# Hybrid sequence model: gated recurrence, two attention kinds, gated feed-forward

A Trainium2 kernel in raw Bass, and a series of changes to it. Each change is traced through the code, then its result is given.

The sync queue streams weight blocks from DRAM into a four-slot ring. ACT and the vector engine split each block into a high and a low part, and the tensor engine multiplies it against activations split the same way. Results land in PSUM banks, are evacuated by ACT or the vector engine, and most intermediates share one SBUF buffer, `work`, whose units are reused phase by phase. The Pool engine handles side DMAs, memsets and part of the elementwise work. Ordering between engines, and between most of one engine's own dependent instructions, comes from hand-placed semaphore counts.

## The inputs

The reference program's inputs, by name, type and shape:

~~~text
x: float32 [1, 256, 1024]
mix_norm_pre: float32 [1, 1024]
mix_norm_post: float32 [1, 1024]
w_in: float32 [1, 1024, 7696]
conv_a_w: float32 [1, 4, 1280]
conv_a_b: float32 [1, 1280]
w_rg_a: float32 [1, 16, 80, 80]
b_rg_a: float32 [1, 1280]
w_rg_x: float32 [1, 16, 80, 80]
b_rg_x: float32 [1, 1280]
lru_lambda: float32 [1, 1280]
b_forget: float32 [1, 16]
b_merge: float32 [1, 2, 1024]
w_proj_a: float32 [1, 1280, 1024]
w_proj_b: float32 [1, 1024, 1024]
w_out: float32 [1, 1024, 1024]
ffn_norm_pre: float32 [1, 1024]
ffn_norm_post: float32 [1, 1024]
w_up: float32 [1, 1024, 6144]
conv_f_w: float32 [1, 3, 6144]
conv_f_b: float32 [1, 6144]
w_down: float32 [1, 3072, 1024]
norm_mix_2: float32 [2, 1024]
norm_ffn_2: float32 [2, 1024]
hgrn_w_in_2: float32 [1, 1024, 4096]
hgrn_lb_logits_2: float32 [2, 1024]
hgrn_out_norm_2: float32 [1, 1024]
hgrn_w_out_2: float32 [1, 1024, 1024]
moba_w_in_2: float32 [1, 1024, 3072]
moba_w_out_2: float32 [1, 1024, 1024]
rel_bias_table_2: float32 [32, 8]
ffn_w13_2: float32 [2, 1024, 5632]
ffn_w2_2: float32 [2, 2816, 1024]
final_norm_2: float32 [1024]
~~~

## The kernel

This version passes the check below. Parts that the changes do not touch are left out, as marked.

~~~python
from contextlib import ExitStack
import concourse.bass as bass
from concourse import mybir
F32 = mybir.dt.float32
F32R = mybir.dt.float32r
I32 = mybir.dt.int32
ACT = mybir.ActivationFunctionType
ALU = mybir.AluOpType
AX = mybir.AxisListType
P = 128
S = 256
D = 1024
C = D // P
D_RNN = 1280
R = D_RNN // P
RNN_BLOCK = 80
H_FOX, DH_FOX = 16, 64
H_MOBA, DH_MOBA = 8, 128
BUCKETS = 32
F1 = 3 * D // P
F2 = 2816 // P
EPS = 1e-6
LRU_C = 8.0
NEG = -1.0e30
BLK = 8
RING = 4
BANKS = 4
HI_AHEAD, LO_AHEAD = 4, 3
PHASES = [("xa", R, R), ("v", C, C), ("gates", 8, 0), ("ga", R, R), ("qk", 2 * C, 2 * C), ("sa", C, C), ("sb", C, C),
# ... lines 30 to 33 left out
PART, TILE = {}, {}
# ... lines 35 to 38 left out
PARTS, TILES = _p, _t
GATE_IN = [[0, 1], [0, 1, 2], [1, 2, 3], [2, 3, 4], [3, 4]]
GATE_PARTS = [[0, 1, 2], [3, 4]]
COLS, NCOL = {}, 0
for _name, _n in [("mix_pre", C), ("mix_post", C), ("conv_w", 4 * R), ("conv_b", R), ("b_a", R), ("b_x", R),
                  ("lam", R), ("b_merge", 2 * C), ("ffn_pre", C), ("ffn_post", C), ("fconv_w", 3 * 2 * F1),
                  ("fconv_b", 2 * F1), ("norm_mix", 2 * C), ("norm_ffn", 2 * C), ("lb", 2 * C), ("out_norm", C),
                  ("final", C), ("b_forget", 1)]:
    COLS[_name] = NCOL
    NCOL += _n
EXT = 3 * P
LEVELS = 8
UNITS = 82
def build(nc, stream, par_d, x_d, wf_d, table_d, onehot_d, ident_d, mask_d, lmask_d, out_d):
    scr = nc.dram_tensor("bias_rows", [H_MOBA, P, EXT], F32, kind="Internal")
    with ExitStack() as ctx:
        def sb(name, shape, dt=F32):
            return ctx.enter_context(nc.sbuf_tensor(name, shape, dt))
        def sem(name):
            return ctx.enter_context(nc.semaphore(name))
        raw = sb("raw", [P, RING, BLK * P])
        w_hi = sb("w_hi", [P, RING, BLK * P], F32R)
        w_lo = sb("w_lo", [P, RING, BLK * P], F32R)
        h_hi = sb("h_hi", [P, C, S], F32R)
        h_lo = sb("h_lo", [P, C, S], F32R)
        u_hi = sb("u_hi", [P, F1, S], F32R)
        u_lo = sb("u_lo", [P, F1, S], F32R)
        F = sb("work", [P, UNITS, S])
# ... lines 67 to 77 left out
        bank = [ctx.enter_context(nc.psum_tensor(f"bank{i}", [P, 512], F32)) for i in range(8)]
        def flat(ap):
            return ap.rearrange("p u t -> p (u t)")
        X = F[:, 52:60, :]
        RSTD = F[:, 81, :]
        SQT, ACC, SQL = F[:, 24, :], F[:, 25, :], F[:, 26, :]
        M = F[:, 12:20, :]
        SQ, HT = F[:, 60:68, :], F[:, 32:40, :]
        ext = flat(F[0:H_MOBA, 60:62, :])[:, 0:EXT]
        onehot = flat(F[0:BUCKETS, 44:46, :])[:, 0:EXT]
        table = F[0:BUCKETS, 46, 0:H_MOBA]
        XA, GA, XC = F[:, 0:10, :], F[:, 0:10, :], F[:, 10:20, :]
        QZ = [F[:, 20:28, :], F[:, 52:60, :]]
        K, V = F[:, 28:36, :], F[:, 36:44, :]
        WF_HI, WF_LO = (u[:, 2 * R + 2, 0:C * H_FOX] for u in (u_hi, u_lo))
        CUM_TWO, EYE_R = u_hi[:, 2 * R, :], u_hi[:, 2 * R + 1, 0:H_FOX]
        CUM_HI, CUM_LO = u_hi[0:H_FOX, 2 * R, :], u_hi[32:32 + H_FOX, 2 * R, :]
        SGA, SGB = F[:, 44:52, :], F[:, 52:60, :]
        RG, IG, ASQ = F[:, 60:70, :], F[:, 70:80, :], F[:, 48:50, :]
        PRA, PRB = F[:, 70:78, :], F[:, 0:8, :]
        UB, YB, GB, PB, GR = F[:, 0:4, :], F[:, 4:8, :], F[:, 8:10, :], F[:, 10:12, :], F[:, 0:2, :]
        FG, CUM, KK, QS = F[:, 0:8, :], F[:, 8:16, :], F[:, 16:24, :], F[:, 24:32, :]
        INP, OG = F[:, 32:40, :], F[:, 40:48, :]
        LM = flat(F[:, 48:52, :]).bitcast(I32).rearrange("p (l t) -> p l t", l=LEVELS)
        EB = [F[:, 0:8, :], F[:, 60:68, :]]
        PD = F[:, 68:76, :].rearrange("p u (z t) -> p (u z) t", z=2)
        PX = F[:, 76:80, :].rearrange("p u (z t) -> p (u z) t", z=2)
        ONES_ROW = F[:, 80, :]
        OC, OH = F[:, 8:16, :], F[:, 16:24, :]
        MQ, MK, MV = F[:, 0:8, :], F[:, 8:16, :], F[:, 32:40, :]
        BIAS = flat(F[:, 68:80, :]).rearrange("p (h e) -> p h e", h=H_MOBA)
        def col(name, c=0):
            return par[:, COLS[name] + c:COLS[name] + c + 1]
        def dcol(name, e):
            return par[:, bass.ds(e + COLS[name], 1)]
        D_SP, D_NSP, D_LB, D_1LB, D_T, D_E, D_EPS = 0, 10, 20, 28, 36, 46, 63
        touch = der[:, 62:63]
        RCOL = der[:, 64:66]
        landed = [sem(f"part_landed{i}") for i in range(RING)]
        hi_ready, lo_ready = sem("hi_ready"), sem("lo_ready")
        part_done, evacuated = sem("part_done"), sem("evacuated")
        x_in = [sem(f"x_half_in{i}") for i in range(2)]
        par_in, wf_in, tab_in, cst_in, x_back, lm_in, bias_in = (
            sem(n) for n in ("par_in", "wf_in", "table_in", "const_in", "x_back", "lmask_in", "bias_in"))
        ext_out, out_done = sem("bias_rows_out"), sem("out_done")
        ones_ready = sem("ones_ready")
        sq_ready, stat_done, rms_ready, rstd_ready = (
            sem(n) for n in ("square_ready", "stat_done", "rms_ready", "rstd_ready"))
        ht_ready, hh_ready, hl_ready, x_ready = sem("h_ready"), sem("h_hi_ready"), sem("h_lo_ready"), sem("x_ready")
        post_t, post_pool = sem("post_scaled"), sem("post_scaled_by_pool")
        ext_mm, ext_ready = sem("bias_rows_made"), sem("bias_rows_ready")
        act_step, dve_step, pool_step = sem("act_step"), sem("dve_step"), sem("pool_step")
        der_ready, sp_ln, lb_exp = sem("derived_ready"), sem("softplus_ln"), sem("lb_exp")
        f_mm, f_ln, cum_ready, cumt_mm, cumt_ready, cum_split, cum_zero, cum_eye, qz_zero = (
            sem(n) for n in ("f_mm", "f_ln", "cum_ready", "cum_t_mm", "cum_t_ready", "cum_split", "cum_zeroed", "head_rows",
                             "queries_zeroed"))
        tap_done, taps_done, xch_ready, xcl_ready = (
            sem(n) for n in ("tap_done", "taps_done", "xc_hi_ready", "xc_lo_ready"))
        gates_evac, ix_done, tanh_done, decay_done, gain_done, root_done, scan_done, ya_done, yah, yal = (
            sem(n) for n in ("gates_evac", "ix_done", "tanh_done", "decay_done", "gain_done", "root_done",
                             "scan_done", "ya_done", "ya_hi_ready", "ya_lo_ready"))
        s_mm, s_evac, mx_done, negmax, exp_done, rsum_done, p_ready, pt_mm, pt_copied, pv_mm, y_hi, y_lo = (
            sem(n) for n in ("scores_mm", "scores_evac", "max_done", "negmax_ready", "exp_done", "rsum_ready",
                             "probs_ready", "probs_t_mm", "probs_t_copied", "pv_mm", "y_hi_ready", "y_lo_ready"))
        merged, mh, ml = sem("merged"), sem("merged_hi"), sem("merged_lo")
# ... lines 143 to 161 left out
        def lin(i, m, c):
            return c if isinstance(i, int) else i * m + c
        class Chain:
            def __init__(self, eng, s):
                self.eng, self.s, self.n = eng, s, 0
            def wait(self, ins):
                ins.then_inc(self.s, 1)
                self.n += 1
                self.eng.wait_ge(self.s, self.n)
        NORMS = {n: i for i, n in enumerate(["mix", "post", "ffn", "post2", "n0", "o", "f0", "n1", "f1", "final"])}
        X_SRC = {"ffn": (x_ready, 0), "n0": (x_ready, C), "f0": (x_ready, 2 * C), "n1": (evacuated, TILE["down1"]),
                 "f1": (evacuated, TILE["mo"]), "final": (evacuated, TILE["down2"])}
        PAIR_SUMS = ["mix", "ffn", "n0"]
        POOL_SUMS = ["post", "post2", "o", "f0", "n1", "f1", "final"]
        LAST_BY_ACT = ["post", "post2", "final"]
        NEXT = {"mix": "mix_pre", "ffn": "ffn_pre", "n0": "norm_mix", "f0": "norm_ffn", "n1": "norm_mix",
                "f1": "norm_ffn"}
        GAIN0 = {"mix": 0, "ffn": 0, "n0": 0, "f0": 0, "n1": C, "f1": C}
        SCANS = {}
        for t in range(R):
            SCANS.setdefault(H_FOX + 5 + (2 * t + 1) // 3, []).append(t)
        H_COUNT = {n: 8 * i for i, n in enumerate(["mix", "ffn", "n0", "f0", "n1", "f1"])}
# ... lines 184 to 192 left out
            def load(i, c):
                sp.wait_ge(lo_ready, lin(i, RING, c) - RING + 1)
                src = (stream[bass.ds(lin(i, RING, c), 1), :, :].rearrange("o p f -> p (o f)")
                       if not isinstance(i, int) else stream[c])
                sp.dma_start(raw[:, c % RING, :], src).then_inc(landed[c % RING], 16)
# ... lines 198 to 203 left out
        def _(act):
            A = nc.scalar.activation
            def hi(i, m, c):
                if isinstance(i, int) and c >= PARTS:
                    return
                slot = c % RING
                act.wait_ge(landed[slot], lin(i, 16 * m // RING, 16 * (c // RING + 1)))
                A(w_hi[:, slot, :], raw[:, slot, :], ACT.Copy).then_inc(hi_ready, 1)
            def multiplied(c, i=0, m=0):
                act.wait_ge(part_done, lin(i, m, c + 1))
            def out_of(t):
                return bank[t % BANKS][:, 0:S]
            def rms(norm, columns=False):
                act.wait_ge(stat_done, NORMS[norm] + 1)
                A(RSTD, bank[4][:, 0:S], ACT.Sqrt, scale=1.0 / D, bias=der[:, D_EPS:D_EPS + 1]).then_inc(rms_ready, 1)
                if columns:
                    A(RCOL, bank[4][:, S:S + 2], ACT.Sqrt, scale=1.0 / D,
                      bias=der[:, D_EPS:D_EPS + 1]).then_inc(col_rms, 1)
            def split(norm, c):
                if norm == "mix":
                    act.wait_ge(x_in[2 * c // C], 16)
                else:
                    act.wait_ge(X_SRC[norm][0], X_SRC[norm][1] + c + 1)
                A(h_hi[:, c, :], X[:, c, :], ACT.Copy, scale=col(NEXT[norm], GAIN0[norm] + c)).then_inc(hh_ready, 1)
                if norm in ("ffn", "n0"):
                    A(SQ[:, c, :], X[:, c, :], ACT.Square).then_inc(sq_ready, 1)
# ... lines 230 to 241 left out
            for p in range(R // 2):
# ... lines 243 to 251 left out
                if p == 0:
                    act.wait_ge(ext_mm, 1)
                    A(ext, bank[5][0:H_MOBA, 0:EXT], ACT.Copy).then_inc(ext_ready, 1)
                for t in pair:
                    if p >= 1:
                        act.wait_ge(taps_done, t - 1)
                        A(u_hi[:, t - 2, :], XC[:, t - 2, :], ACT.Copy).then_inc(xch_ready, 1)
            for t in (R - 2, R - 1):
                act.wait_ge(taps_done, t + 1)
                A(u_hi[:, t, :], XC[:, t, :], ACT.Copy).then_inc(xch_ready, 1)
            def exponentials():
                act.wait_ge(f_normed, 1)
# ... lines 264 to 274 left out
            def logarithms():
                act.wait_ge(act_step, 5)
                A(az, az, ACT.Ln, bias=1.0).then_inc(f_ln, 1)
                A(der[:, D_SP:D_SP + R], e_lam, ACT.Ln, bias=1.0).then_inc(sp_ln, 1)
            lam, e_lam = par[:, COLS["lam"]:COLS["lam"] + R], der[:, D_T:D_T + R]
            z, az = att_s[0:H_FOX, 0, 0:S], att_s[0:H_FOX, 1, 0:S]
            def token_pair(name, n, dst, scale):
                multiplied(PART[name] + n + 1)
                for tok in range(2):
                    src = out_of(TILE[name] + n + tok)
                    A(dst[:, 4 * tok + n // 2, :], src, ACT.Copy, scale=scale[:, tok:tok + 1]).then_inc(evacuated, 1)
                for j in range(2):
                    hi(0, 0, PART[name] + n + j + HI_AHEAD)
            act.wait_ge(col_ready, 1)
            for n in range(0, C, 2):
                token_pair("v", n, V, RCOL)
                if n == 2:
                    exponentials()
                if n == 4:
                    logarithms()
                    A(touch, touch, ACT.Sigmoid)
            act.wait_ge(ext_out, 16)
            for n in range(8):
                multiplied(PART["gates"] + n)
                m, g = n // 4, n // 2 % 2
                for j, o in enumerate(GATE_PARTS[n % 2]):
                    src = bank[4 + 2 * (n % 2) + j // 2][:, j % 2 * S:j % 2 * S + S]
                    dst, b = (IG, "b_x") if m == 0 else (RG, "b_a")
                    A(dst[:, 5 * g + o, :], src, ACT.Sigmoid, bias=col(b, 5 * g + o)).then_inc(gates_evac, 1)
                hi(0, 0, PART["gates"] + n + HI_AHEAD)
            act.wait_ge(der_ready, 4)
            def lru_decay(t):
                act.wait_ge(ix_done, t + 1)
                act.wait_ge(gates_evac, R + t + 1)
                A(XC[:, t, :], RG[:, t, :], ACT.Tanh, scale=der[:, D_SP + t:D_SP + t + 1]).then_inc(tanh_done, 1)
                act.wait_ge(tanh_done, t + 1)
                A(RG[:, t, :], RG[:, t, :], ACT.Exp, scale=der[:, D_NSP + t:D_NSP + t + 1]).then_inc(decay_done, 1)
            for t in range(R):
                lru_decay(t)
                multiplied(PART["ga"] + t)
                A(GA[:, t, :], out_of(TILE["ga"] + t), ACT.Copy).then_inc(evacuated, 1)
                hi(0, 0, PART["ga"] + t + HI_AHEAD)
            def lru_gelu():
                act.wait_ge(ga_normed, R)
                A(GA, GA, ACT.Gelu_apprx_tanh).then_inc(gelu_done, 1)
            def lru_root():
                act.wait_ge(gain_done, R)
                A(XC, XC, ACT.Sqrt).then_inc(root_done, 1)
            def lru_out(t):
                act.wait_ge(ya_done, t + 1)
                A(u_hi[:, R + t, :], GA[:, t, :], ACT.Copy).then_inc(yah, 1)
            def exps(n):
                b = n % 2
                act.wait_ge(negmax, n + 1)
                for j, (a, e) in enumerate([(0, P), (P, EXT)]):
                    A(att_s[:, b, a:e], att_s[:, b, a:e], ACT.Exp, bias=stat_s[:, b, 2 + j:3 + j],
                      accum_out=stat_s[:, b, 4 + j:5 + j]).then_inc(exp_done, 1)
            def copy_pt(n):
                act.wait_ge(pt_mm, n + 1)
                if n >= 2:
                    act.wait_ge(pv_mm, n - 1)
                A(att_pt[:, n % 2, :], bank[6][:, 0:EXT], ACT.Copy).then_inc(pt_copied, 1)
            def head_out(n, t):
                act.wait_ge(pv_mm, n + 1)
                A(u_hi[:, t, :], bank[7][:, 0:S], ACT.Copy).then_inc(y_hi, 1)
            def merge_gate(n):
                act.wait_ge(evacuated, TILE["sa"] + n + 1)
                dst = (SGA if n < C else SGB)[:, n % C, :]
                A(dst, dst, ACT.Sigmoid, bias=col("b_merge", n)).then_inc(sg_ready, 1)
# ... lines 344 to 372 left out
            for t in range(C):
# ... lines 374 to 376 left out
                if t == C - 1:
                    A(SQL, out_of(TILE["wo"] + t), ACT.Square).then_inc(last_sq, 1)
                A(M[:, t, :], out_of(TILE["wo"] + t), ACT.Copy).then_inc(evacuated, 1)
                if t == C - 1:
                    rms("post")
# ... lines 382 to 530 left out
        def _(dve):
            v = nc.vector
            chain = Chain(dve, dve_step)
            def lo(i, m, c):
                if isinstance(i, int) and c >= PARTS:
                    return
                slot = c % RING
                dve.wait_ge(hi_ready, lin(i, m, c + 1))
                v.tensor_tensor(w_lo[:, slot, :], raw[:, slot, :], w_hi[:, slot, :].bitcast(F32),
                                ALU.subtract).then_inc(lo_ready, 1)
            def multiplied(c, i=0, m=0):
                dve.wait_ge(part_done, lin(i, m, c + 1))
            def out_of(t):
                return bank[t % BANKS][:, 0:S]
            def step(name, j):
                lo(0, 0, PART[name] + j + LO_AHEAD)
            def columns(n):
                dve.wait_ge(col_mm, n)
                v.tensor_copy(RCOL, bank[4][:, S:S + 2]).then_inc(col_ready, 1)
            def rstd(norm, with_columns=False):
                dve.wait_ge(rms_ready, NORMS[norm] + 1)
                v.reciprocal(RSTD, RSTD).then_inc(rstd_ready, 1)
                if with_columns:
                    dve.wait_ge(col_rms, 1)
                    v.reciprocal(RCOL, RCOL).then_inc(col_ready, 1)
                dve.wait_ge(rstd_ready, NORMS[norm] + 1)
            def h_low(norm, c):
                dve.wait_ge(hh_ready, H_COUNT[norm] + c + 1)
                v.scalar_tensor_tensor(out=h_lo[:, c, :], in0=X[:, c, :], scalar=col(NEXT[norm], GAIN0[norm] + c),
                                       in1=h_hi[:, c, :].bitcast(F32), op0=ALU.mult,
                                       op1=ALU.subtract).then_inc(hl_ready, 1)
            def normed(dst, t):
                v.tensor_tensor(dst, out_of(t), RSTD, ALU.mult).then_inc(evacuated, 1)
            def add_normed(norm, gain, n0, after):
                rstd(norm)
                def scaled(c):
                    if c % 2 == 0:
                        dve.wait_ge(evacuated, TILE["wo" if norm == "post" else "down"] + c + 1)
                        v.tensor_tensor(M[:, c, :], M[:, c, :], RSTD, ALU.mult).then_inc(post_t, 1)
                scaled(0)
                for c in range(C):
# ... lines 572 to 591 left out
            for r, l in enumerate((l0, l1)):
                v.tensor_tensor(der[:, D_E + C * r:D_E + C * r + C], l, der[:, D_LB:D_LB + C],
                                ALU.subtract).then_inc(der_ready, 1)
            dve.wait_ge(wf_in, 16)
            v.tensor_copy(WF_HI, wf[:, :]).then_inc(wf_split, 1)
            dve.wait_ge(wf_split, 1)
            v.tensor_tensor(WF_LO, wf[:, :], WF_HI.bitcast(F32), ALU.subtract).then_inc(wf_split, 1)
            lo(0, 0, 2)
            step("xa", 0)
            rstd("mix")
            for p in range(R // 2):
# ... lines 603 to 611 left out
                for j in (1, 2, 3):
                    for t in pair:
# ... lines 614 to 617 left out
                        ins = v.scalar_tensor_tensor(out=XC[:, t, j:S], in0=XA[:, t, 0:S - j],
                                                     scalar=col("conv_w", (3 - j) * R + t), in1=XC[:, t, j:S],
                                                     op0=ALU.mult, op1=ALU.add)
                        ins.then_inc(taps_done if j == 3 else tap_step, 1)
            def parameters():
                lam = par[:, COLS["lam"]:COLS["lam"] + R]
# ... lines 624 to 635 left out
                v.tensor_scalar(der[:, D_1LB:D_1LB + C], der[:, D_LB:D_LB + C], -1.0, 1.0, ALU.mult,
                                ALU.add).then_inc(der_ready, 1)
            def forget_sums():
                dve.wait_ge(f_ln, 1)
                z, az = att_s[0:H_FOX, 0, 0:S], att_s[0:H_FOX, 1, 0:S]
                chain.wait(v.tensor_scalar(z, z, 0.0, None, ALU.min))
                chain.wait(v.tensor_tensor(az, az, z, ALU.subtract))
                chain.wait(v.memset(z, 1.0))
                v.tensor_tensor_scan(ncum[:, :], z, az, 0.0, ALU.mult, ALU.add).then_inc(cum_ready, 1)
                dve.wait_ge(cum_zero, 2)
                dve.wait_ge(cum_ready, 1)
                v.tensor_copy(CUM_HI, ncum[:, :]).then_inc(cum_split, 1)
                dve.wait_ge(cum_split, 1)
                v.tensor_tensor(CUM_LO, ncum[:, :], CUM_HI.bitcast(F32), ALU.subtract).then_inc(cum_split, 1)
                dve.wait_ge(cst_in, 32)
                for o in (0, 32):
                    v.tensor_copy(EYE_R[o:o + H_FOX, :], ident[o:o + H_FOX, o:o + H_FOX]).then_inc(cum_eye, 1)
            for n in range(C):
                step("v", n)
                if n == 0:
                    dve.wait_ge(f_mm, 1)
                    v.tensor_tensor(att_s[0:H_FOX, 0, 0:S], bank[7][0:H_FOX, 0:S], RSTD[0:H_FOX, :],
                                    ALU.mult).then_inc(f_normed, 1)
            for n in range(8):
                step("gates", n)
                if n == 0:
# ... lines 662 to 664 left out
            def lru_gain(t):
                dve.wait_ge(square_done, t + 1)
                v.scalar_tensor_tensor(out=XC[:, t, :], in0=ASQ[:, t % 2, :], scalar=1.0, in1=XC[:, t, :],
                                       op0=ALU.add, op1=ALU.mult).then_inc(gain_done, 1)
            def lru_scan(t):
                dve.wait_ge(b_done, t + 1)
                v.tensor_tensor_scan(XC[:, t, :], RG[:, t, :], IG[:, t, :], 0.0, ALU.mult,
                                     ALU.add).then_inc(scan_done, 1)
            def lru_lo(t):
                dve.wait_ge(yah, t + 1)
                v.tensor_tensor(u_lo[:, R + t, :], GA[:, t, :], u_hi[:, R + t, :].bitcast(F32),
                                ALU.subtract).then_inc(yal, 1)
            def maxima(n):
                b = n % 2
# ... lines 679 to 691 left out
            def head_low(t, count):
                dve.wait_ge(y_hi, count)
                v.tensor_tensor(u_lo[:, t, :], bank[7][:, 0:S], u_hi[:, t, :].bitcast(F32),
                                ALU.subtract).then_inc(y_lo, 1)
            def fox_shift(n):
                b = n % 2
# ... lines 698 to 700 left out
                for j, (a, e) in enumerate([(0, P), (P, EXT)]):
                    v.scalar_tensor_tensor(out=att_s[:, b, a:e], in0=bank[4 + b][:, a:e], scalar=cum_t[:, j, n:n + 1],
                                           in1=mask[:, a:e], op0=ALU.add, op1=ALU.add).then_inc(s_evac, 1)
            dve.wait_ge(cst_in, 32)
            for t in range(R):
                step("ga", t)
                if t >= 1:
                    lru_gain(t - 1)
                if t == 4:
                    dve.wait_ge(cumt_mm, 1)
                    v.tensor_scalar(cum_t[:, :, :], bank[7][:, 0:2 * H_FOX].rearrange("p (b h) -> p b h", b=2), -1.0,
                                    None, ALU.mult).then_inc(cumt_ready, 1)
            dve.wait_ge(cumt_ready, 1)
            dve.wait_ge(evacuated, TILE["qk"])
            for s in range(4 * C):
                step("qk", s)
# ... lines 717 to 722 left out
                for t in SCANS.get(s - 3, []):
                    lru_lo(t)
                multiplied(PART["qk"] + s)
                t = s // 2 % C
                if s >= 2 * C:
                    normed((SGA if s < 3 * C else SGB)[:, s % C, :], TILE["qk"] + s)
                elif s % 2:
                    normed(K[:, t, :], TILE["qk"] + s)
                else:
                    for o in (0, DH_FOX):
                        rows = slice(o, o + DH_FOX)
                        ins = v.scalar_tensor_tensor(out=QZ[o // DH_FOX][rows, t, :], in0=out_of(TILE["qk"] + s)[rows, :],
                                                     scalar=DH_FOX ** -0.5, in1=RSTD[rows, :], op0=ALU.mult,
                                                     op1=ALU.mult)
                    ins.then_inc(evacuated, 1)
                if s == 0:
                    lru_gain(R - 1)
                if 0 <= s - 2 < H_FOX:
                    fox_shift(s - 2)
                    maxima(s - 2)
            dve.wait_ge(sg_ready, 2 * C)
            for t in range(C):
                last = (R * t + R - 1) // BLK
                for n in range((R * t - 1) // BLK + 1 if t else 0, last + 1):
                    step("pa", n)
                multiplied(PART["pa"] + last)
                v.tensor_tensor(PRA[:, t, :], out_of(TILE["pa"] + t), SGA[:, t, :], ALU.mult).then_inc(evacuated, 1)
            def merged_low(t):
                dve.wait_ge(mh, t + 1)
                v.tensor_tensor(h_lo[:, t, :], PRA[:, t, :], h_hi[:, t, :].bitcast(F32), ALU.subtract).then_inc(ml, 1)
            for t in range(C):
                step("pb", t)
                if t >= 1:
                    merged_low(t - 1)
                multiplied(PART["pb"] + t)
                v.tensor_tensor(PRB[:, t, :], out_of(TILE["pb"] + t), SGB[:, t, :], ALU.mult).then_inc(evacuated, 1)
                dve.wait_ge(evacuated, TILE["pb"] + t + 1)
                v.tensor_tensor(PRA[:, t, :], PRA[:, t, :], PRB[:, t, :], ALU.add).then_inc(merged, 1)
# ... lines 761 to 764 left out
            add_normed("post", "mix_post", 0, "ffn")
            def up_pair(i, p, first=False):
                pair = (2 * p, 2 * p + 1)
                for j in pair:
# ... lines 769 to 793 left out
            def gate_key(t):
                dve.wait_ge(f_raw, t + 1)
                v.tensor_scalar(FG[:, t, :], FG[:, t, :], der[:, D_1LB + t:D_1LB + t + 1],
                                der[:, D_LB + t:D_LB + t + 1], ALU.mult, ALU.add).then_inc(f_ready, 1)
                dve.wait_ge(f_ready, t + 1)
                v.tensor_scalar(KK[:, t, :], FG[:, t, :], -1.0, 1.0, ALU.mult, ALU.add).then_inc(k_ready, 1)
# ... lines 800 to 807 left out
            for t in range(C):
# ... lines 809 to 816 left out
                for c in {2: [0, 1], 3: [2], 4: [3], 5: [4, 5], 6: [6], 7: [7]}.get(t, []):
                    v.tensor_tensor_scan(CUM[:, c, :], ONES_ROW, CUM[:, c, :], 0.0, ALU.mult,
                                         ALU.add).then_inc(hcum_ready, 1)
            def halves(ap, l):
                w = flat(ap).rearrange("p (n b) -> p n b", b=2 ** l)
                return w[:, :, 0:2 ** (l - 1)], w[:, :, 2 ** (l - 1):]
# ... lines 823 to 830 left out
            def level_keys(l):
                klow, _ = halves(KK, l)
                elow, _ = halves(EB[l % 2], l)
                dve.wait_ge(dec_ready, l)
                v.tensor_tensor(elow, elow, klow, ALU.mult).then_inc(x_low, 1)
# ... lines 836 to 894 left out
            def add_branch(name, per, norm):
                for j in range(per * C):
# ... lines 897 to 900 left out
                    if j % per == per - 1:
                        multiplied(PART[name] + j)
                        v.tensor_tensor(X[:, t, :], X[:, t, :], out_of(TILE[name] + t), ALU.add).then_inc(evacuated, 1)
                if norm != "final":
                    h_low(norm, C - 1)
            def swiglu(name, norm, pairs0):
                step(name, 0)
                rstd(norm)
                def pair_tile(i, j, first=False):
                    multiplied(PART[name] + j, i, 4)
                    if j % 2 == 0:
# ... lines 912 to 960 left out
            for c in range(C):
                if c % 4 != 3:
                    dve.wait_ge(fin_scaled, c + 1)
                    v.tensor_tensor(HT[:, c, :], HT[:, c, :], RSTD, ALU.mult).then_inc(ht_ready, 1)
        @block.gpsimd
        def _(pool):
            g = nc.gpsimd
            chain = Chain(pool, pool_step)
            def pair_sums(norm):
                for c in range(1, C, 2):
                    pool.wait_ge(sq_ready, C * PAIR_SUMS.index(norm) + c + 1)
                    g.tensor_tensor(SQ[:, c, :], SQ[:, c, :], SQ[:, c - 1, :], ALU.add).then_inc(pair_sum, 1)
                    if c == 3:
                        pool.wait_ge(pair_sum, 5 * PAIR_SUMS.index(norm) + 2)
                        g.tensor_tensor(SQ[:, 3, :], SQ[:, 3, :], SQ[:, 1, :], ALU.add).then_inc(pair_sum, 1)
            pool.dma_start(onehot, onehot_d).then_inc(tab_in, 16)
            pool.dma_start(table, table_d).then_inc(tab_in, 16)
            pool.dma_start(wf[:, :], wf_d).then_inc(wf_in, 16)
            pool.dma_start(ident[:, :], ident_d).then_inc(cst_in, 16)
            pool.dma_start(mask[:, :], mask_d).then_inc(cst_in, 16)
            g.memset(ONES_ROW, 1.0).then_inc(one_row, 1)
            g.memset(CUM_TWO.bitcast(F32), 0.0).then_inc(cum_zero, 1)
            g.memset(EYE_R.bitcast(F32), 0.0).then_inc(cum_zero, 1)
            pair_sums("mix")
            for t in range(R):
                pool.wait_ge(xch_ready, t + 1)
                g.tensor_tensor(u_lo[:, t, :], XC[:, t, :], u_hi[:, t, :].bitcast(F32),
                                ALU.subtract).then_inc(xcl_ready, 1)
            pool.wait_ge(ext_ready, 1)
            pool.dma_start(bass.AP(tensor=scr, offset=0, ap=[[P * EXT, H_MOBA], [EXT, P], [1, EXT]]),
                           ext.rearrange("h (o e) -> h o e", o=1).to_broadcast([H_MOBA, P, EXT])).then_inc(ext_out, 16)
            pool.wait_ge(hh_ready, C)
            pool.wait_ge(hl_ready, C)
            for q in QZ:
                g.memset(q, 0.0).then_inc(qz_zero, 1)
            for t in range(R):
                pool.wait_ge(gates_evac, t + 1)
                pool.wait_ge(xcl_ready, R)
                g.tensor_tensor(IG[:, t, :], IG[:, t, :], XC[:, t, :], ALU.mult).then_inc(ix_done, 1)
            for t in range(R):
                pool.wait_ge(decay_done, t + 1)
                if t >= 2:
                    pool.wait_ge(gain_done, t - 1)
                g.tensor_tensor(ASQ[:, t % 2, :], RG[:, t, :], RG[:, t, :], ALU.mult).then_inc(square_done, 1)
                pool.wait_ge(evacuated, TILE["ga"] + t + 1)
                g.tensor_tensor(GA[:, t, :], GA[:, t, :], RSTD, ALU.mult).then_inc(ga_normed, 1)
            pool.wait_ge(root_done, 1)
            for t in range(R + 2):
                if t < R:
                    g.tensor_tensor(IG[:, t, :], IG[:, t, :], XC[:, t, :], ALU.mult).then_inc(b_done, 1)
                if t >= 2:
                    pool.wait_ge(scan_done, t - 1)
                    pool.wait_ge(gelu_done, 1)
                    g.tensor_tensor(GA[:, t - 2, :], GA[:, t - 2, :], XC[:, t - 2, :], ALU.mult).then_inc(ya_done, 1)
            pool.wait_ge(merged, C)
            pool.dma_start(X, x_d).then_inc(x_back, 16)
            pool.dma_start(LM, lmask_d).then_inc(lm_in, 16)
            pool.wait_ge(ml, C)
            g.memset(PD, 0.0).then_inc(pd_zero, 1)
            for pair in range(2):
                g.memset(PB[:, pair, 0:1], 0.0).then_inc(pair_free, 1)
            def squares(norm, src, count, n0):
                N = C - 1 if norm in LAST_BY_ACT else C
                for c in range(N):
# ... lines 1025 to 1027 left out
                    else:
                        chain.wait(g.tensor_tensor(SQT, src[:, c, :], src[:, c, :], ALU.mult))
                        ins = g.tensor_tensor(ACC, ACC, SQT, ALU.add)
                        if c < N - 1:
                            chain.wait(ins)
                        else:
                            ins.then_inc(acc_ready, 1)
            def half_scaled(norm):
                pool.wait_ge(rstd_ready, NORMS[norm] + 1)
                for c in range(1, C, 2):
                    g.tensor_tensor(M[:, c, :], M[:, c, :], RSTD, ALU.mult).then_inc(post_pool, 1)
            def products(i, pair, pairs0, tiles_ready, t0):
                pool.wait_ge(gate_ready, lin(i, 2, pairs0 + pair + 1))
# ... lines 1041 to 1045 left out
                pool.wait_ge(uh_ready, lin(i, 2, pairs0 + pair + 1))
                g.tensor_tensor(dst_l, PB[:, pair:pair + 1, :], dst_h.bitcast(F32), ALU.subtract).then_inc(ul_ready, 1)
            def swiglu(name, pairs0):
                with pool.Fori(0, F2 // 2) as i:
                    for pair in range(2):
                        products(i, pair, pairs0, evacuated, TILE[name])
# ... lines 1052 to 1059 left out
            pair_sums("n0")
            def halves(ap, l):
                w = flat(ap).rearrange("p (n b) -> p n b", b=2 ** l)
                return w[:, :, 0:2 ** (l - 1)], w[:, :, 2 ** (l - 1):]
            def level_args(l):
                low, up = halves(CUM, l)
                n, h = low.shape[1], low.shape[2]
                if l >= 3:
                    pool.wait_ge(lev_mm, 4 + 2 * (l - 2))
                g.tensor_tensor(halves(EB[l % 2], l)[1], up, low[:, :, h - 1:h].to_broadcast([P, n, h]),
                                ALU.subtract).then_inc(arg_up, 1)
            pool.wait_ge(hcum_ready, C)
            level_args(1)
# ... lines 1073 to 1080 left out
            swiglu("up1", F1)
            pool.wait_ge(ext_out, 16)
            for j, (a, e) in enumerate([(0, P), (P, EXT)]):
                pool.dma_start(BIAS[:, :, a:e], bass.AP(tensor=scr, offset=255 - P * j,
                               ap=[[EXT - 1, P], [P * EXT, H_MOBA], [1, e - a]])).then_inc(bias_in, 16)
            squares("n1", X, *X_SRC["n1"])
            squares("f1", X, *X_SRC["f1"])
# ... lines 1088 to 1091 left out
            for c in range(3, C, 4):
                g.tensor_tensor(HT[:, c, :], HT[:, c, :], RSTD, ALU.mult).then_inc(ht_pool, 1)
        @block.tensor
        def _(pe):
            mm = nc.tensor.matmul
            def three(out, slot, b, r_hi, r_lo, start, stop):
                s = slice(b * P, (b + 1) * P)
                mm(out, w_hi[:, slot, s], r_hi, start=start, stop=False)
                mm(out, w_hi[:, slot, s], r_lo, start=False, stop=False)
                return mm(out, w_lo[:, slot, s], r_hi, start=False, stop=stop)
            def free_bank(i, m, t):
                if t >= BANKS or not isinstance(i, int):
                    pe.wait_ge(evacuated, lin(i, m, t - BANKS + 1))
            def tile(i, c, t, x_hi=h_hi, x_lo=h_lo, low=None, n0=0, blocks=range(BLK)):
                if blocks[0] == 0:
                    pe.wait_ge(lo_ready, lin(i, 4, c + 1))
                    free_bank(i, 4, t)
                for b in blocks:
                    if low is not None:
                        pe.wait_ge(low, n0 + b + 1)
                    last = three(bank[t % BANKS][:, 0:S], c % RING, b, x_hi[:, b, :], x_lo[:, b, :], b == 0,
                                 b == BLK - 1)
                if blocks[-1] == BLK - 1:
                    last.then_inc(part_done, 1)
            def tiles(c, t, n, x_hi=h_hi, x_lo=h_lo):
                with pe.Fori(0, n // 4) as i:
                    for j in range(4):
                        tile(i, c + j, t + j, x_hi, x_lo)
# ... lines 1120 to 1130 left out
            def keep_clock(n):
                for _ in range(n):
                    mm(bank[5][:, S:S + P], ones[:, :], ones[:, :], start=True, stop=True)
            def pair_stat(norm):
                for n, b in ((3, 3), (4, 5), (5, 7)):
                    pe.wait_ge(pair_sum, 5 * PAIR_SUMS.index(norm) + n)
                    last = mm(bank[4][:, 0:S], ones[:, :], SQ[:, b, :], start=(b == 3), stop=(b == C - 1))
                last.then_inc(stat_done, 1)
            def columns(norm):
                pe.wait_ge(rstd_ready, NORMS[norm] + 1)
                for tok in range(2):
                    last = mm(bank[4][:, S + tok:S + tok + 1], RSTD[0:1, tok * P:(tok + 1) * P], ones[0:1, 0:1],
                              start=True, stop=True)
                last.then_inc(col_mm, 1)
# ... lines 1145 to 1196 left out
            pe.wait_ge(tab_in, 32)
            mm(bank[5][0:H_MOBA, 0:EXT], table, onehot, start=True, stop=True).then_inc(ext_mm, 1)
            for t in range(2, R):
                if t == 6:
# ... lines 1201 to 1203 left out
            for c in range(C):
# ... lines 1205 to 1207 left out
                last = mm(out, WF_LO[:, ws], h_hi[:, c, :], start=False, stop=(c == C - 1))
            last.then_inc(f_mm, 1)
            for n in range(0, C, 2):
                for tok in range(2):
# ... lines 1212 to 1214 left out
            for n in range(8):
# ... lines 1216 to 1226 left out
                last.then_inc(part_done, 1)
            pe.wait_ge(cst_in, 32)
            pe.wait_ge(cum_ready, 1)
            for b in range(2):
                last = nc.tensor.transpose(bank[7][:, b * H_FOX:(b + 1) * H_FOX], ncum[:, b * P:(b + 1) * P],
                                           ident[0:H_FOX, 0:H_FOX])
            last.then_inc(cumt_mm, 1)
            tiles(PART["ga"], TILE["ga"], 8)
            for t in range(8, R):
                tile(0, PART["ga"] + t, TILE["ga"] + t)
            def transposes(n):
                b = n % 2
                pe.wait_ge(p_ready, 2 * n + 2)
                if n >= 1:
                    pe.wait_ge(pt_copied, n)
                for j in range(3):
                    ks = slice(j * P, (j + 1) * P)
                    last = nc.tensor.transpose(bank[6][:, ks], att_s[:, b, ks], ident[:, :])
                last.then_inc(pt_mm, 1)
            def fox_scores(h):
                t, out = h // 2, bank[4 + h % 2]
                pe.wait_ge(evacuated, TILE["qk"] + 2 * t + 2)
                if h >= 2:
                    pe.wait_ge(s_evac, 2 * h - 2)
                sel = EYE_R[:, h:h + 1].to_broadcast([P, P])
                for a, e, qb in ((0, P, 0), (P, EXT, 1)):
                    mm(out[:, a:e], QZ[h % 2][:, t, qb * P:(qb + 1) * P], K[:, t, 0:e - a], start=True, stop=False)
                    last = mm(out[:, a:e], sel, CUM_TWO[:, 0:e - a], start=False, stop=True)
                last.then_inc(s_mm, 1)
            def values(n, out, vt):
                pe.wait_ge(pt_copied, n + 1)
                pt = att_pt[:, n % 2, :]
                mm(out[:, 0:P], vt(0), pt[:, 0:P], start=True, stop=True)
                mm(out[:, P:S], vt(0), pt[:, P:2 * P], start=True, stop=False)
                mm(out[:, P:S], vt(1), pt[:, 2 * P:EXT], start=False, stop=True).then_inc(pv_mm, 1)
            def fox_values(h):
                if h >= 2 and h % 2 == 0:
                    pe.wait_ge(y_lo, h // 2)
                o = h % 2 * DH_FOX
                values(h, bank[7][o:o + DH_FOX, 0:S],
                       lambda kb: flat(V[:, 4 * kb:4 * kb + 4, :])[:, h * DH_FOX:(h + 1) * DH_FOX])
            pe.wait_ge(gates_evac, 2 * R)
            pe.wait_ge(cumt_ready, 1)
            pe.wait_ge(cum_split, 2)
            pe.wait_ge(cum_eye, 2)
            pe.wait_ge(qz_zero, 2)
            for s in range(3 * C):
                tile(0, PART["qk"] + s, TILE["qk"] + s)
                if 0 <= s - 4 < H_FOX:
                    transposes(s - 4)
                if 0 <= s - 2 < H_FOX:
                    fox_scores(s - 2)
                if 0 <= s - 5 < H_FOX:
                    fox_values(s - 5)
            tiles(PART["sb"], TILE["sb"], C)
# ... lines 1282 to 1361 left out
                def it(tok):
                    return flat(INP[:, 4 * tok:4 * tok + 4, :])[:, c * P:(c + 1) * P]
# ... lines 1364 to 1379 left out
            def moba_scores(h):
                out = bank[4 + h % 2]
                pe.wait_ge(evacuated, TILE["mqk"] + 2 * h + 2)
                pe.wait_ge(s_evac, 2 * (H_FOX + h) - 2)
                mm(out[:, 0:P], MQ[:, h, 0:P], MK[:, h, 0:P], start=True, stop=True)
                mm(out[:, P:EXT], MQ[:, h, P:S], MK[:, h, :], start=True, stop=True).then_inc(s_mm, 1)
            def moba_values(h):
                pe.wait_ge(y_lo, C + h)
                values(H_FOX + h, bank[7][:, 0:S], lambda kb: flat(MV[:, 4 * kb:4 * kb + 4, :])[:, h * P:(h + 1) * P])
# ... lines 1389 to 1399 left out
            def first(t, blocks):
                tile(0, PART["mo"] + t, TILE["mo"] + t, u_hi, u_lo, y_lo, C, blocks)
# ... lines 1402 to 1425 left out
def kernel(**inputs):
# ... lines 1427 to 1439 left out
    def packed(w):
        k, n = w.shape
        b = w.reshape(k // P, P, n // P, P).transpose(2, 0, 1, 3).reshape(-1, BLK, P, P)
        return b.transpose(0, 2, 1, 3).reshape(-1, P, BLK * P)
# ... lines 1444 to 1455 left out
    def paired(w):
        k, n = w.shape
        return w.reshape(k, 2, n // (2 * P), P).transpose(0, 2, 1, 3).reshape(k, n)
# ... lines 1459 to 1473 left out
    def cols(x):
        return x.reshape(-1, P).T
# ... lines 1476 to 1498 left out
    aps = [nc.dram_tensor("in_" + n, x.shape, mybir.dt.from_np(x.dtype), kind="ExternalInput").ap()
           for n, x in arrays.items()]
    out = nc.dram_tensor("out", (P, C, S), F32, kind="ExternalOutput").ap()
# ... lines 1502 to 1506 left out
~~~

## The check

Each version is built for the chip and then run in the instruction-level simulator with its race detector on. The run must end, and the outputs must be finite and agree with the reference within bounds. A version can fail by a data race (a PSUM bank conflict among them), a semaphore race, a deadlock, NaN or inf, wrong values, a read of memory that it has not written, or a refusal by the build. The simulator fills memory that was never written with NaN and refuses most reads of bytes that still belong to an earlier tile.

## Change 1, to the kernel above

~~~diff
--- before.py
+++ after.py
@@ -991,8 +991,8 @@
                            ext.rearrange("h (o e) -> h o e", o=1).to_broadcast([H_MOBA, P, EXT])).then_inc(ext_out, 16)
             pool.wait_ge(hh_ready, C)
             pool.wait_ge(hl_ready, C)
-            for q in QZ:
-                g.memset(q, 0.0).then_inc(qz_zero, 1)
+            for o, q in ((0, QZ[1]), (DH_FOX, QZ[0])):
+                g.memset(q[o:o + DH_FOX, :, :], 0.0).then_inc(qz_zero, 1)
             for t in range(R):
                 pool.wait_ge(gates_evac, t + 1)
                 pool.wait_ge(xcl_ready, R)
~~~

The change replaces the two whole-plane memsets of `QZ` with memsets of rows 0 to 63 of `QZ[1]` and rows 64 to 127 of `QZ[0]`. Two things are to be checked: whether the rows left out of the memsets are all written by the vector engine before `fox_scores` reads them, and whether `qz_zero` still reaches the 2 that the tensor engine awaits.

The vector engine's even steps write `QZ[o // DH_FOX][rows, t, :]` for o = 0 and 64: rows 0–63 of `QZ[0]` and rows 64–127 of `QZ[1]`, for all 8 values of t. The memsets take the other two halves, and `fox_scores` waits for `evacuated` at `TILE["qk"] + 2 * t + 2`, so every row it reads is written. Each memset raises `qz_zero` once, which makes the 2 that the tensor engine awaits. Both places hold.

The fault lies on the Pool queue. The `u_lo[:, t, :]` subtractions queued just before span 128 partitions, so Q7 core 4 writes partitions 64–79. The second memset starts at partition 64, so those 16 rows are its first share and fall to core 0.

The Trainium skill's GPSIMD Engine Reference says that a core begins the next instruction once its own share is done. The waits in between are on `ext_ready`, `hh_ready` and `hl_ready`, raised by ACT and the vector engine; Pool awaits `xcl_ready` no earlier than the following loop. Cores 4 and 0 can therefore write the same partitions at once, a data race.

Verdict: it fails with a data race.

Result: the version failed with a data race.

~~~text
RaceCondition: Serialization hazard (Pool instruction with Q7 core 4 writing SBUF partitions 64-79 then Pool instruction with Q7 core 0 writing SBUF partitions 64-79): the earlier instruction is Pool instruction #28 and engine Pool is only synchronized with Pool instructions through #18 when the current instruction issues; two Q7 cores both reading, or both writing, the same 16 SBUF partitions at the same time can corrupt data and hang the Pool engine (seen on trn2 hardware). Make the Pool engine wait for the earlier instruction's completion before it issues the current one.
Earlier instruction:
[cut]
~~~

## Change 2, to the kernel above

~~~diff
--- before.py
+++ after.py
@@ -51,6 +51,7 @@
 UNITS = 82
 def build(nc, stream, par_d, x_d, wf_d, table_d, onehot_d, ident_d, mask_d, lmask_d, out_d):
     scr = nc.dram_tensor("bias_rows", [H_MOBA, P, EXT], F32, kind="Internal")
+    row = nc.dram_tensor("bias_row", [H_MOBA, EXT], F32, kind="Internal")
     with ExitStack() as ctx:
         def sb(name, shape, dt=F32):
             return ctx.enter_context(nc.sbuf_tensor(name, shape, dt))
@@ -119,7 +120,7 @@
         x_in = [sem(f"x_half_in{i}") for i in range(2)]
         par_in, wf_in, tab_in, cst_in, x_back, lm_in, bias_in = (
             sem(n) for n in ("par_in", "wf_in", "table_in", "const_in", "x_back", "lmask_in", "bias_in"))
-        ext_out, out_done = sem("bias_rows_out"), sem("out_done")
+        row_out, ext_out, out_done = sem("bias_row_out"), sem("bias_rows_out"), sem("out_done")
         ones_ready = sem("ones_ready")
         sq_ready, stat_done, rms_ready, rstd_ready = (
             sem(n) for n in ("square_ready", "stat_done", "rms_ready", "rstd_ready"))
@@ -293,7 +294,7 @@
                 if n == 4:
                     logarithms()
                     A(touch, touch, ACT.Sigmoid)
-            act.wait_ge(ext_out, 16)
+            act.wait_ge(row_out, 16)
             for n in range(8):
                 multiplied(PART["gates"] + n)
                 m, g = n // 4, n // 2 % 2
@@ -987,8 +988,7 @@
                 g.tensor_tensor(u_lo[:, t, :], XC[:, t, :], u_hi[:, t, :].bitcast(F32),
                                 ALU.subtract).then_inc(xcl_ready, 1)
             pool.wait_ge(ext_ready, 1)
-            pool.dma_start(bass.AP(tensor=scr, offset=0, ap=[[P * EXT, H_MOBA], [EXT, P], [1, EXT]]),
-                           ext.rearrange("h (o e) -> h o e", o=1).to_broadcast([H_MOBA, P, EXT])).then_inc(ext_out, 16)
+            pool.dma_start(bass.AP(tensor=row, offset=0, ap=[[EXT, H_MOBA], [1, EXT]]), ext).then_inc(row_out, 16)
             pool.wait_ge(hh_ready, C)
             pool.wait_ge(hl_ready, C)
             for q in QZ:
@@ -1012,6 +1012,9 @@
                     pool.wait_ge(scan_done, t - 1)
                     pool.wait_ge(gelu_done, 1)
                     g.tensor_tensor(GA[:, t - 2, :], GA[:, t - 2, :], XC[:, t - 2, :], ALU.mult).then_inc(ya_done, 1)
+            pool.wait_ge(row_out, 16)
+            pool.dma_start(bass.AP(tensor=scr, offset=0, ap=[[P * EXT, H_MOBA], [EXT, P], [1, EXT]]),
+                           bass.AP(tensor=row, offset=0, ap=[[EXT, H_MOBA], [0, P], [1, EXT]])).then_inc(ext_out, 16)
             pool.wait_ge(merged, C)
             pool.dma_start(X, x_d).then_inc(x_back, 16)
             pool.dma_start(LM, lmask_d).then_inc(lm_in, 16)
~~~

The change stores `ext` once to a DRAM tensor `row`, and later fills `scr` by a broadcast DMA from `row`. Two things are to be checked: whether `row_out` at 16 covers every read of `ext` before the sigmoids overwrite its bytes through `RG`, and whether `row` has landed before the second DMA reads it and `scr` before the `BIAS` loads do.

`ext` lies on partitions 0–7 of work units 60 and 61. `IG` is units 70–79 and `RG` units 60–69, so the sigmoids that touch its bytes are among those into `RG` at n = 4. The line that reads `ext` is the DMA into `row`, issued after `pool.wait_ge(ext_ready, 1)`. That DMA alone raises `row_out`, and the Trainium skill's page "DMA: Bandwidth & Descriptors" states that the full 16 means all data has landed. ACT awaits it ahead of the whole gates loop. ACT raises `ext_ready` and all ten `xch_ready` earlier in its own program, so Pool can issue the DMA and the wait ends.

`row` holds 8 × 384 elements, all stored by the first DMA. Pool awaits `row_out` at 16 before issuing the second DMA, which reads each row 128 times through a step of 0 and writes [8, 128, 384], the whole of `scr`. `ext_out` counts that DMA alone, and `pool.wait_ge(ext_out, 16)` stands ahead of the `BIAS` loads on the same queue. Both places hold.

Verdict: it passes the check.

Result: the version passed the check.

## Change 3, to the kernel above

~~~diff
--- before.py
+++ after.py
@@ -979,8 +979,6 @@
             pool.dma_start(ident[:, :], ident_d).then_inc(cst_in, 16)
             pool.dma_start(mask[:, :], mask_d).then_inc(cst_in, 16)
             g.memset(ONES_ROW, 1.0).then_inc(one_row, 1)
-            g.memset(CUM_TWO.bitcast(F32), 0.0).then_inc(cum_zero, 1)
-            g.memset(EYE_R.bitcast(F32), 0.0).then_inc(cum_zero, 1)
             pair_sums("mix")
             for t in range(R):
                 pool.wait_ge(xch_ready, t + 1)
~~~

The change deletes the two Pool memsets that zero `CUM_TWO` and `EYE_R` and increment `cum_zero`. Two things are to be checked: whether every partition of `CUM_TWO` and `EYE_R` that the matmuls in `fox_scores` read is written beforehand, and whether `cum_zero` still reaches the 2 that the vector engine awaits in `forget_sums`.

`fox_scores` reads `CUM_TWO[:, 0:e - a]` and a column of `EYE_R` on all 128 partitions. `forget_sums` writes rows 0–15 and 32–47 of each; the other 96 rows got their zeros from the deleted memsets. That is a read of unwritten memory, but it lies behind `pe.wait_ge(cum_split, 2)`, which is never passed, as follows.

The deleted lines gave `cum_zero` its two increments, so it stays at 0, and the vector engine parks at `dve.wait_ge(cum_zero, 2)`. `CUM_HI` and `CUM_LO` stand behind that wait, so `cum_split` stays at 0. `forget_sums` is queued before the "ga" loop, since that loop awaits `cumt_mm`, which needs `cum_ready` from it.

Let L weight parts have their low half by then. The queue is in order, so `lo_ready` freezes at L. The tensor engine needs L + 1 to multiply the next part, so `part_done` freezes too, and ACT parks in `multiplied`. Pool starves on counts that ACT feeds. The sync queue's `load` of part L + 4 also needs `lo_ready` at L + 1. Every engine waits: a deadlock.

Verdict: it deadlocks.

Result: the version deadlocked.

~~~text
DeadlockException: Deadlock detected!
simulate(): machine quiescent with 21 timeline(s) still parked — deadlock:
  core 0 I-11482: parked on SemWait { wait: SyncWait { sync_type: semaphore, id: 105, ant_name: Some("lo_ready"), wait_mode: sem_ge_reg, wait_value: None, wait_reg: Some("SP_tmp_84") }, receive_overhead_ns: 0 }
  core 0 I-1885: parked on SemWait { wait: SyncWait { sync_type: semaphore, id: 144, ant_name: Some("cum_zeroed"), wait_mode: sem_ge_imm, wait_value: Some(2), wait_reg: None }, receive_overhead_ns: 11 }
  core 0 I-287: parked on SemWait { wait: SyncWait { sync_type: semaphore, id: 106, ant_name: Some("part_done"), wait_mode: sem_ge_imm, wait_value: Some(23), wait_reg: None }, receive_overhead_ns: 8 }
[cut]
~~~
